# Folding the first MoE layer's norm gain into its router weights at the end of the mixer block

A Trainium2 kernel in raw Bass, reviewed for correctness before it was run.

## The reference

~~~python
import jax
import jax.numpy as jnp
from jax import lax
import numpy as np
D_MODEL = 1024
BATCH = 1
SEQ = 1024
DEPTH = 2
N_EVEN = (DEPTH + 1) // 2
N_ODD = DEPTH // 2
HEAD_DIM = 64
ATTN_HEADS = D_MODEL // (2 * HEAD_DIM)
ATTN_KV_HEADS = max(1, ATTN_HEADS // 4)
WINDOW = 128
ATTN_BLOCK = 128
SSM_D_INNER = D_MODEL // 2
SSM_HEAD_DIM = 64
SSM_HEADS = SSM_D_INNER // SSM_HEAD_DIM
SSM_GROUPS = 2
SSM_D_STATE = 128
SSM_CONV = 4
SSM_CHUNK = 128
SSM_CONV_CH = SSM_D_INNER + 2 * SSM_GROUPS * SSM_D_STATE
Q_COLS = ATTN_HEADS * HEAD_DIM
KV_COLS = ATTN_KV_HEADS * HEAD_DIM
MIX_WIDTH = Q_COLS + SSM_D_INNER
IN_COLS = Q_COLS + 2 * KV_COLS + SSM_D_INNER + SSM_CONV_CH + SSM_HEADS
CONV_CH = D_MODEL
CONV_KERNEL = 31
MOE_GROUPS = 4
MOE_EXPERTS_PER_GROUP = 8
MOE_EXPERTS = MOE_GROUPS * MOE_EXPERTS_PER_GROUP
MOE_TOP_K = 2
EXPERT_FF = D_MODEL // 2
MOE_BLOCK = 128
RMS_EPS = 1e-6
LN_EPS = 1e-5
kernel_name = 'hybrid_swa_ssd_conformer_hmoe'
def rms_norm(x, g):
    xf = x.astype(jnp.float32)
    y = xf * lax.rsqrt(jnp.mean(xf * xf, axis=-1, keepdims=True) + RMS_EPS)
    return (y * g.astype(jnp.float32)).astype(x.dtype)
def layer_norm(x, g, b):
    xf = x.astype(jnp.float32)
    mu = jnp.mean(xf, axis=-1, keepdims=True)
    var = jnp.mean(jnp.square(xf - mu), axis=-1, keepdims=True)
    y = (xf - mu) * lax.rsqrt(var + LN_EPS)
    return (y * g.astype(jnp.float32) + b.astype(jnp.float32)).astype(x.dtype)
def causal_depthwise_conv(x, w, b):
    k_width, ch = w.shape
    y = lax.conv_general_dilated(
        x, w[:, None, :].astype(x.dtype), window_strides=(1,), padding=[(k_width - 1, 0)],
        dimension_numbers=('NWC', 'WIO', 'NWC'), feature_group_count=ch)
    return y + b.astype(x.dtype)
def sliding_window_sink_attention(q, k, v, sinks):
    bsz, seq, n_heads, dh = q.shape
    n_kv = k.shape[2]
    rep = n_heads // n_kv
    blk = ATTN_BLOCK
    nb = seq // blk
    qb = q.reshape(bsz, nb, blk, n_kv, rep, dh)
    kb = k.reshape(bsz, nb, blk, n_kv, dh)
    vb = v.reshape(bsz, nb, blk, n_kv, dh)
    pad = ((0, 0), (1, 0), (0, 0), (0, 0), (0, 0))
    kk = jnp.concatenate([jnp.pad(kb, pad)[:, :-1], kb], axis=2)
    vv = jnp.concatenate([jnp.pad(vb, pad)[:, :-1], vb], axis=2)
    s = jnp.einsum('bnqkgd,bnskd->bnkgqs', qb, kk).astype(jnp.float32) * (dh ** -0.5)
    qi = jnp.arange(blk)[:, None]
    kj = jnp.arange(2 * blk)[None, :]
    rel = qi + blk - kj
    band = (rel >= 0) & (rel < WINDOW)
    real_key = (jnp.arange(nb)[:, None, None] > 0) | (kj >= blk)[None]
    mask = band[None] & real_key
    s = jnp.where(mask[None, :, None, None], s, -jnp.inf)
    sink = sinks.astype(jnp.float32).reshape(n_kv, rep)[None, None, :, :, None, None]
    m = jnp.maximum(jnp.max(s, axis=-1, keepdims=True), sink)
    p = jnp.exp(s - m)
    denom = jnp.sum(p, axis=-1, keepdims=True) + jnp.exp(sink - m)
    probs = (p / denom).astype(v.dtype)
    o = jnp.einsum('bnkgqs,bnskd->bnqkgd', probs, vv)
    return o.reshape(bsz, seq, n_heads * dh)
def ssd_chunked_scan(x, dt, a_coef, bm, cm):
    bsz, seq, n_heads, hp = x.shape
    n_groups, n_state = bm.shape[2], bm.shape[3]
    r = n_heads // n_groups
    lc = SSM_CHUNK
    nc = seq // lc
    xc = (x.astype(jnp.float32) * dt[..., None]).reshape(bsz, nc, lc, n_groups, r, hp)
    ac = (dt * a_coef).reshape(bsz, nc, lc, n_groups, r)
    bc = bm.astype(jnp.float32).reshape(bsz, nc, lc, n_groups, n_state)
    cc = cm.astype(jnp.float32).reshape(bsz, nc, lc, n_groups, n_state)
    a_cum = jnp.cumsum(ac, axis=2)
    seg = a_cum[:, :, :, None] - a_cum[:, :, None, :]
    tril = jnp.tril(jnp.ones((lc, lc), dtype=bool))[None, None, :, :, None, None]
    decay = jnp.exp(jnp.where(tril, seg, -jnp.inf))
    cb = jnp.einsum('bclgn,bcsgn->bclsg', cc, bc)
    y_diag = jnp.einsum('bclsgr,bcsgrp->bclgrp', cb[..., None] * decay, xc)
    decay_to_end = jnp.exp(a_cum[:, :, -1:] - a_cum)
    states = jnp.einsum('bclgn,bclgrp->bcgrpn', bc, decay_to_end[..., None] * xc)
    chunk_decay = jnp.exp(a_cum[:, :, -1])
    def step(h, inp):
        st, dec = inp
        return h * dec[..., None, None] + st, h
    h0 = jnp.zeros((bsz, n_groups, r, hp, n_state), jnp.float32)
    _, h_in = lax.scan(step, h0, (jnp.swapaxes(states, 0, 1), jnp.swapaxes(chunk_decay, 0, 1)))
    h_in = jnp.swapaxes(h_in, 0, 1)
    y_off = jnp.einsum('bclgn,bcgrpn->bclgrp', cc, h_in) * jnp.exp(a_cum)[..., None]
    return (y_diag + y_off).reshape(bsz, seq, n_heads, hp)
def mamba2_heads(z, xbc, dt, conv_w, conv_b, dt_bias, a_log, d_skip, out_norm_g):
    bsz, seq, _ = z.shape
    xbc = jax.nn.silu(causal_depthwise_conv(xbc, conv_w, conv_b))
    xs, bm, cm = jnp.split(xbc, [SSM_D_INNER, SSM_D_INNER + SSM_GROUPS * SSM_D_STATE], axis=-1)
    dt = jax.nn.softplus(dt.astype(jnp.float32) + dt_bias.astype(jnp.float32))
    a_coef = -jnp.exp(a_log.astype(jnp.float32))
    xh = xs.reshape(bsz, seq, SSM_HEADS, SSM_HEAD_DIM)
    y = ssd_chunked_scan(xh, dt, a_coef,
                         bm.reshape(bsz, seq, SSM_GROUPS, SSM_D_STATE),
                         cm.reshape(bsz, seq, SSM_GROUPS, SSM_D_STATE))
    y = y + d_skip.astype(jnp.float32)[:, None] * xh.astype(jnp.float32)
    y = y.reshape(bsz, seq, SSM_D_INNER) * jax.nn.silu(z.astype(jnp.float32))
    return rms_norm(y, out_norm_g).astype(z.dtype)
def attn_ssd_mixer(h, w_in, q_norm_g, k_norm_g, sinks, conv_w, conv_b, dt_bias, a_log, d_skip,
                   out_norm_g, w_out):
    bsz, seq, _ = h.shape
    proj = h @ w_in
    cuts = np.cumsum([Q_COLS, KV_COLS, KV_COLS, SSM_D_INNER, SSM_CONV_CH]).tolist()
    q, k, v, z, xbc, dt = jnp.split(proj, cuts, axis=-1)
    q = rms_norm(q.reshape(bsz, seq, ATTN_HEADS, HEAD_DIM), q_norm_g)
    k = rms_norm(k.reshape(bsz, seq, ATTN_KV_HEADS, HEAD_DIM), k_norm_g)
    v = v.reshape(bsz, seq, ATTN_KV_HEADS, HEAD_DIM)
    y_attn = sliding_window_sink_attention(q, k, v, sinks)
    y_ssm = mamba2_heads(z, xbc, dt, conv_w, conv_b, dt_bias, a_log, d_skip, out_norm_g)
    return jnp.concatenate([y_attn, y_ssm], axis=-1) @ w_out
def conformer_conv_module(h, w_pw1, b_pw1, w_dw, b_dw, ln_g, ln_b, w_pw2, b_pw2):
    u = h @ w_pw1 + b_pw1
    u = u[..., :CONV_CH] * jax.nn.sigmoid(u[..., CONV_CH:])
    u = causal_depthwise_conv(u, w_dw, b_dw)
    u = jax.nn.silu(layer_norm(u, ln_g, ln_b))
    return u @ w_pw2 + b_pw2
def hierarchical_moe(h, w_group, b_group, w_expert, b_expert, w_gate_up, w_down):
    bsz, seq, dm = h.shape
    n_tok = bsz * seq
    xt = h.reshape(n_tok, dm)
    g_logits = (xt @ w_group).astype(jnp.float32) + b_group.astype(jnp.float32)
    g_sel = jnp.argmax(g_logits, axis=-1)
    g_w = jnp.take_along_axis(jax.nn.softmax(g_logits, axis=-1), g_sel[:, None], axis=-1)[:, 0]
    e_all = (xt @ w_expert).astype(jnp.float32).reshape(n_tok, MOE_GROUPS, MOE_EXPERTS_PER_GROUP)
    e_all = e_all + b_expert.astype(jnp.float32)[None]
    e_logits = jnp.take_along_axis(e_all, g_sel[:, None, None], axis=1)[:, 0]
    top_v, top_i = lax.top_k(e_logits, MOE_TOP_K)
    gate = (g_w[:, None] * jax.nn.softmax(top_v, axis=-1)).reshape(-1)
    eid = (g_sel[:, None] * MOE_EXPERTS_PER_GROUP + top_i).reshape(-1)
    n_slots = n_tok * MOE_TOP_K
    tok = jnp.arange(n_slots) // MOE_TOP_K
    order = jnp.argsort(eid)
    eid_s, tok_s, gate_s = eid[order], tok[order], gate[order]
    counts = jnp.bincount(eid, length=MOE_EXPERTS)
    starts = jnp.cumsum(counts) - counts
    padded = (counts + MOE_BLOCK - 1) // MOE_BLOCK * MOE_BLOCK
    pends = jnp.cumsum(padded)
    pstarts = pends - padded
    row = pstarts[eid_s] + (jnp.arange(n_slots) - starts[eid_s])
    n_rows = n_slots + MOE_EXPERTS * MOE_BLOCK
    n_blocks = n_rows // MOE_BLOCK
    buf = jnp.zeros((n_rows, dm), h.dtype).at[row].set(xt[tok_s])
    block_expert = jnp.minimum(
        jnp.searchsorted(pends, jnp.arange(n_blocks) * MOE_BLOCK, side='right'), MOE_EXPERTS - 1)
    def expert_block(args):
        xb, e = args
        gu = xb @ w_gate_up[e]
        return (jax.nn.silu(gu[:, :EXPERT_FF]) * gu[:, EXPERT_FF:]) @ w_down[e]
    out = lax.map(expert_block, (buf.reshape(n_blocks, MOE_BLOCK, dm), block_expert))
    y_s = out.reshape(n_rows, dm)[row] * gate_s[:, None].astype(h.dtype)
    y = jnp.zeros((n_tok, dm), h.dtype).at[tok_s].add(y_s)
    return y.reshape(bsz, seq, dm)
def setup_inputs(seed: int = 0) -> dict:
    key = jax.random.key(seed)
    ks = iter(jax.random.split(key, 48))
    def nrm(shape, scale):
        return jax.random.normal(next(ks), shape, jnp.float32) * scale
    def gain(shape):
        return 1.0 + nrm(shape, 0.05)
    ne, no = N_EVEN, N_ODD
    u = jax.random.uniform(next(ks), (ne, SSM_HEADS), jnp.float32)
    dt0 = jnp.exp(u * (np.log(0.1) - np.log(0.001)) + np.log(0.001)).astype(jnp.float32)
    dt_bias = dt0 + jnp.log(-jnp.expm1(-dt0))
    a_log = jnp.log(jax.random.uniform(next(ks), (ne, SSM_HEADS), jnp.float32, 1.0, 16.0))
    return {
        'x': nrm((BATCH, SEQ, D_MODEL), 1.0),
        'mix_norm_g': gain((ne, D_MODEL)),
        'w_in': nrm((ne, D_MODEL, IN_COLS), D_MODEL ** -0.5),
        'q_norm_g': gain((ne, HEAD_DIM)),
        'k_norm_g': gain((ne, HEAD_DIM)),
        'attn_sinks': nrm((ne, ATTN_HEADS), 1.0),
        'ssm_conv_w': nrm((ne, SSM_CONV, SSM_CONV_CH), SSM_CONV ** -0.5),
        'ssm_conv_b': nrm((ne, SSM_CONV_CH), 0.02),
        'ssm_dt_bias': dt_bias,
        'ssm_a_log': a_log,
        'ssm_d': gain((ne, SSM_HEADS)),
        'ssm_out_norm_g': gain((ne, SSM_D_INNER)),
        'w_out': nrm((ne, MIX_WIDTH, D_MODEL), MIX_WIDTH ** -0.5),
        'conv_norm_g': gain((no, D_MODEL)),
        'conv_w_pw1': nrm((no, D_MODEL, 2 * CONV_CH), D_MODEL ** -0.5),
        'conv_b_pw1': nrm((no, 2 * CONV_CH), 0.02),
        'conv_w_dw': nrm((no, CONV_KERNEL, CONV_CH), CONV_KERNEL ** -0.5),
        'conv_b_dw': nrm((no, CONV_CH), 0.02),
        'conv_ln_g': gain((no, CONV_CH)),
        'conv_ln_b': nrm((no, CONV_CH), 0.02),
        'conv_w_pw2': nrm((no, CONV_CH, D_MODEL), CONV_CH ** -0.5),
        'conv_b_pw2': nrm((no, D_MODEL), 0.02),
        'moe_norm_g': gain((DEPTH, D_MODEL)),
        'moe_w_group': nrm((DEPTH, D_MODEL, MOE_GROUPS), D_MODEL ** -0.5),
        'moe_b_group': nrm((DEPTH, MOE_GROUPS), 0.01),
        'moe_w_expert': nrm((DEPTH, D_MODEL, MOE_EXPERTS), D_MODEL ** -0.5),
        'moe_b_expert': nrm((DEPTH, MOE_GROUPS, MOE_EXPERTS_PER_GROUP), 0.01),
        'moe_w_gate_up': nrm((DEPTH, MOE_EXPERTS, D_MODEL, 2 * EXPERT_FF), D_MODEL ** -0.5),
        'moe_w_down': nrm((DEPTH, MOE_EXPERTS, EXPERT_FF, D_MODEL), EXPERT_FF ** -0.5),
    }
def reference(x, mix_norm_g, w_in, q_norm_g, k_norm_g, attn_sinks, ssm_conv_w, ssm_conv_b,
              ssm_dt_bias, ssm_a_log, ssm_d, ssm_out_norm_g, w_out,
              conv_norm_g, conv_w_pw1, conv_b_pw1, conv_w_dw, conv_b_dw, conv_ln_g, conv_ln_b,
              conv_w_pw2, conv_b_pw2,
              moe_norm_g, moe_w_group, moe_b_group, moe_w_expert, moe_b_expert,
              moe_w_gate_up, moe_w_down):
    for layer in range(DEPTH):
        i = layer // 2
        if layer % 2 == 0:
            x = x + attn_ssd_mixer(rms_norm(x, mix_norm_g[i]), w_in[i], q_norm_g[i], k_norm_g[i],
                                   attn_sinks[i], ssm_conv_w[i], ssm_conv_b[i], ssm_dt_bias[i],
                                   ssm_a_log[i], ssm_d[i], ssm_out_norm_g[i], w_out[i])
        else:
            x = x + conformer_conv_module(rms_norm(x, conv_norm_g[i]), conv_w_pw1[i], conv_b_pw1[i],
                                          conv_w_dw[i], conv_b_dw[i], conv_ln_g[i], conv_ln_b[i],
                                          conv_w_pw2[i], conv_b_pw2[i])
        x = x + hierarchical_moe(rms_norm(x, moe_norm_g[layer]), moe_w_group[layer],
                                 moe_b_group[layer], moe_w_expert[layer], moe_b_expert[layer],
                                 moe_w_gate_up[layer], moe_w_down[layer])
    return x
_drawn_inputs = setup_inputs
def setup_inputs(seed=0):
    import zlib
    import numpy as np
    out = dict(_drawn_inputs(seed))
    spreads = {}
    factors = {'q_norm_g': 3.902,
     'k_norm_g': 2.784,
     'attn_sinks': 28.789,
     'conv_b_pw1': 2.983,
     'conv_ln_b': 4.027,
     'moe_b_group': 4.512,
     'moe_b_expert': 2.991,
     'conv_b_pw2': 2.735}
    for name, (base, spread) in spreads.items():
        noise = np.random.default_rng([zlib.crc32(name.encode()), seed]).standard_normal(out[name].shape)
        drawn = base * np.exp(spread * noise) if base else spread * noise
        out[name] = jnp.asarray(drawn.astype(out[name].dtype))
    for name, factor in factors.items():
        out[name] = (out[name] * factor).astype(out[name].dtype)
    return out
~~~

## The kernel before

This version passed the check below.

Parts that the change does not touch are left out, as marked.

~~~python
from contextlib import ExitStack
import math
import numpy as np
import concourse.bass as bass
import concourse.mybir as mybir
from concourse.alu_op_type import AluOpType as ALU
F32 = mybir.dt.float32
I32 = mybir.dt.int32
BF16 = mybir.dt.bfloat16
ACT = mybir.ActivationFunctionType
AX = mybir.AxisListType
P = 128
D = 1024
T = 1024
NT = T // P
KD = D // P
DH = 64
NH = 8
NKV = 2
NS = 8
DI = 512
CONV_CH = 1024
SCONV = 4
KC = CONV_CH // P
Q0, K0, DT0, Z0, X0 = 0, 512, 768, 776, 1288
IN_COLS = 2312
TAPS = 31
HALO = TAPS - 1
CT = D // P
NG, EG = 4, 8
NE = NG * EG
FF = 512
KF = FF // P
NR = NG + NE
NEG = -1.0e30
RMS_EPS = 1e-6
LN_EPS = 1e-5
MAX_OVER = NE
TB = 32
FIXED, FULL, LARGE = 2, 2, 14
XB, YB = 3, 6
TURNS, LAST_FULL = 12, 18
SQUARED_EARLY = 6
LOGITS_EARLY = (0, 3)
# ... lines 45 to 52 left out
CAP = capacities()
# ... lines 54 to 69 left out
def semaphores(nc, ctx, suffix=""):
# ... lines 71 to 82 left out
    def make(name):
        made.append(ctx.enter_context(nc.semaphore(name + suffix)))
        return made[-1]
    return make
class Trunk:
    def __init__(self, nc, ins, out):
        self.nc, self.i, self.out = nc, ins, out
    def build(self):
        nc = self.nc
        with ExitStack() as ctx:
            self.ctx = ctx
            sb = lambda name, shape, dt=F32: ctx.enter_context(nc.sbuf_tensor(name, shape, dt))
# ... lines 95 to 99 left out
            self.ps = ctx.enter_context(nc.psum_tensor("ps", [P, 8, 512], F32))
            self.rows_loaded = ctx.enter_context(nc.semaphore("rows_loaded"))
            self.router_loaded = ctx.enter_context(nc.semaphore("router_loaded"))
            self.w_loaded = [ctx.enter_context(nc.semaphore(f"w_loaded{p}_")) for p in range(2)]
            self.token_slot = nc.dram_tensor("token_slot", (MAX_OVER * P, 1), I32).ap()
            self.hbuf = nc.dram_tensor("h_rows", (T, D), F32).ap()
            self.ybuf = nc.dram_tensor("y_rows", (2 * T, D), F32).ap()
            self.dma_sems = [{n: ctx.enter_context(nc.semaphore(f"{n}_{layer}")) for n in (
# ... lines 108 to 125 left out
def first_down(k):
    return k.early_wd[:, :].rearrange("p (k n) -> p k n", k=KF)
def load_first_gate_up(k, sp, layer):
    sp.dma_start(first_gate_up(k), k.i["moe_w_gate_up"][layer, 0].rearrange("(p k) n -> p k n", p=P)).then_inc(k.dma_sems[layer]["gu_loaded0"], 16)
def load_first_down(k, sp, layer):
    sp.dma_start(first_down(k), k.i["moe_w_down"][layer, 0].rearrange("(p k) n -> p k n", p=P)).then_inc(k.dma_sems[layer]["wd_loaded0"], 16)
def conformer_w(k):
    return [k.early_wd[:, 2 * KD * P * n:2 * KD * P * (n + 1)].rearrange("p (a k n) -> p a k n", a=2, k=KD) for n in range(2)]
# ... lines 134 to 138 left out
def load_router(k, sp, n):
    I = k.i
    with k.nc.allow_non_contiguous_dma(reason="router weights and a gain by channel"):
        sp.dma_start(k.w_router[n][:, :, 0:NG], I["moe_w_group"][n].rearrange("(k p) n -> p k n", p=P)).then_inc(k.router_loaded, 16)
        sp.dma_start(k.w_router[n][:, :, NG:NR], I["moe_w_expert"][n].rearrange("(k p) n -> p k n", p=P)).then_inc(k.router_loaded, 16)
        sp.dma_start(k.g_moe[n][:], I["moe_norm_g"][n].rearrange("(k p) -> p k", p=P)).then_inc(k.router_loaded, 16)
        sp.dma_start(k.g_exp[n][:], I["moe_norm_g"][n].rearrange("(p k) -> p k", k=KD)).then_inc(k.router_loaded, 16)
        sp.dma_start(k.b_router[n][:, 0:NG], I["moe_b_group"][n].partition_broadcast(P)).then_inc(k.router_loaded, 16)
        sp.dma_start(k.b_router[n][:, NG:NR], I["moe_b_expert"][n].rearrange("g e -> (g e)").partition_broadcast(P)).then_inc(k.router_loaded, 16)
def mixer(k):
    nc, x, ident, upper, ones, mhalf, ps = k.nc, k.x, k.ident, k.upper, k.ones, k.mhalf, k.ps
    I = k.i
    G_IN, CONV_B, CONV_W, G_SSM, G_QK, ROWS = 0, 1, 2, 6, 7, 8
    with ExitStack() as ctx:
        sb = lambda name, shape, dt=F32: ctx.enter_context(nc.sbuf_tensor(name, shape, dt))
# ... lines 154 to 216 left out
        wo_loaded = sem("wo_loaded")
        consts, ident_ready, act_consts = sem("consts"), sem("ident_ready"), sem("act_consts")
        x_squared, rstd_ready, hn_ready, hT_ready = sem("x_squared"), sem("rstd_ready"), sem("hn_ready"), sem("hT_ready")
        hn_turned, qk_turned, q_projected, kv_projected = sem("hn_turned"), sem("qk_turned"), sem("q_proj"), sem("kv_proj")
        z_projected, x0_projected, x1_projected = sem("z_proj"), sem("x0_proj"), sem("x1_proj")
        xb_turned, cb_done, scored, rows_done, probs_turned = sem("xb_turned"), sem("cb_done"), sem("scored"), sem("rows_done"), sem("probs_turned")
        pv_done, y_done, y_turned, o_done = sem("pv_done"), sem("y_done"), sem("y_turned"), sem("o_done")
        q_out, kv_out, z_out, x0_out, x1_out = sem("q_out"), sem("kv_out"), sem("z_out"), sem("x0_out"), sem("x1_out")
        qT_ready, xb_out, cb_out, s_out, rows_out, pT_ready = sem("qT_ready"), sem("xb_out"), sem("cb_out"), sem("s_out"), sem("rows_out"), sem("pT_ready")
        pv_out, y_out, yT_ready, x_added = sem("pv_out"), sem("y_out"), sem("yT_ready"), sem("x_added")
        qk_squared, qk_summed, qk_rstd, qk_normed = sem("qk_squared"), sem("qk_summed"), sem("qk_rstd"), sem("qk_normed")
        maxed, sinkm_ready, probs_ready, esink_ready = sem("maxed"), sem("sinkm_ready"), sem("probs_ready"), sem("esink_ready")
        se_ready, den_ready, normed = sem("se_ready"), sem("den_ready"), sem("normed")
        t_dt_ready, soft_ready, dt_ready, a_ready = sem("t_dt_ready"), sem("soft_ready"), sem("dt_ready"), sem("a_ready")
        seg_ready, dec_ready, mt_ready, xde_ready = sem("seg_ready"), sem("dec_ready"), sem("mt_ready"), sem("xde_ready")
        conv_done, sx_ready, zs_ready = sem("conv_done"), sem("sx_ready"), sem("zs_ready")
        y2_ready, y_squared, y_rstd, ycat_ready = sem("y2_ready"), sem("y_squared"), sem("y_rstd"), sem("ycat_ready")
        halo_ready, s_masked = sem("halo_ready"), sem("s_masked")
        v_ready, mask_ready = sem("v_ready"), sem("mask_ready")
        dve_link, act_link, pool_link = sem("dve_link"), sem("act_link"), sem("pool_link")
        waited = sem("waited")
        tile_squared, tile_rstd = sem("tile_squared"), sem("tile_rstd")
        PJ0, PJ1, TR, S4, S5, B6, B7 = 0, 1, 2, 4, 5, 6, 7
        out_banks = lambda c: {NT - 2: (PJ1, PJ0), NT - 1: (B6, B7)}.get(c, (PJ1, B7)) if isinstance(c, int) else (PJ1, B7)
        def turns(eng, turn):
            turn(0, 0, True, True, 0)
            turn(1, 1, True, True, 0)
            with eng.Fori(1, NT // 2 - 1) as it:
                for p in range(2):
                    turn(it * 2 + p, p, True, True, it)
            turn(NT - 2, 0, True, False, NT // 2 - 1)
            turn(NT - 1, 1, False, False, NT // 2 - 1)
        block = ctx.enter_context(nc.Block())
        @block.sync
        def _(sp):
            tiles = I["x"].rearrange("b (c p) d -> p (b c) d", p=P)
            w = I["w_in"].rearrange("a (k p) n -> p (a k) n", p=P)
            sp.dma_start(x[:, 0, :], tiles[:, 0, :]).then_inc(x0_loaded, 16)
            sp.dma_start(w_in[:, :, Q0:K0], w[:, :, 0:512]).then_inc(wq_loaded, 16)
            sp.dma_start(w_in[:, :, K0:DT0], w[:, :, 512:768]).then_inc(wkv_loaded, 16)
# ... lines 257 to 272 left out
        def _(pool):
            link = Link(pool, pool_link)
            pool.memset(ident[:], 0.0).then_inc(consts, 1)
            pool.memset(upper[:], 1.0).then_inc(consts, 1)
            pool.memset(mhalf[:], -0.5).then_inc(consts, 1)
            pool.memset(mask[:], 0.0).then_inc(consts, 1)
            pool.wait_ge(consts, 4)
            pool.affine_select(out=ident[:], in_=ident[:], compare_op=ALU.not_equal, fill=1.0, base=0,
                               pattern=[[-1, P]], channel_multiplier=1).then_inc(ident_ready, 1)
            pool.affine_select(out=upper[:], in_=upper[:], compare_op=ALU.is_ge, fill=0.0, base=0,
                               pattern=[[1, P]], channel_multiplier=-1).then_inc(consts, 1)
            pool.memset(ones[:], 1.0).then_inc(consts, 1)
            pool.memset(state[:], 0.0).then_inc(consts, 1)
            pool.memset(kT[:], 0.0).then_inc(consts, 1)
            def rstd_of(n0, n1):
                link(pool.tensor_scalar(ss[:, n0:n1], ss[:, n0:n1], 1.0 / D, RMS_EPS, ALU.mult, ALU.add))
                pool.tensor_tensor(rstd[:, n0:n1], ss[:, n0:n1], mhalf[:, n0:n1], ALU.pow).then_inc(rstd_ready, 1)
            pool.wait_ge(x_squared, 1)
            rstd_of(0, 1)
            pool.memset(v[:], 0.0).then_inc(consts, 1)
            pool.memset(cb[:], 0.0).then_inc(consts, 1)
            aff = dict(fill=NEG, base=0, pattern=[[-1, P]], channel_multiplier=1)
            pool.affine_select(out=mask[:, 0, 0:P], in_=mask[:, 0, 0:P], compare_op=ALU.is_ge, **aff).then_inc(consts, 1)
            pool.affine_select(out=mask[:, 1, P:2 * P], in_=mask[:, 1, P:2 * P], compare_op=ALU.is_ge, **aff).then_inc(consts, 1)
            pool.memset(mask[:, 0, P:2 * P], NEG).then_inc(consts, 1)
            seen = dict(fill=NEG, base=0, pattern=[[1, P]], channel_multiplier=-1)
            pool.affine_select(out=mask[:, 1, 0:P], in_=mask[:, 1, 0:P], compare_op=ALU.is_gt, **seen).then_inc(consts, 1)
            pool.wait_ge(consts, 14)
            pool.wait_ge(small_loaded, 16 * 4)
            pool.wait_ge(act_consts, 1)
# ... lines 303 to 338 left out
                    qk_rstd_and_dt(c + 1)
                    pool.wait_ge(rows_done, c + 1)
                    dt_and_rows(c + 1, 1 - p)
                    pool.wait_ge(pv_done, c + 1)
                    take_wait()
                    pool.tensor_copy(v[:, 1 - p, :], kvd[:, P:2 * P]).then_inc(v_ready, 1)
                if p == 0:
                    pool.wait_ge(s_out, 2 * c + 2)
                    take_wait()
                    pool.tensor_copy(mask[:, 0, P:2 * P], mask[:, 1, 0:P]).then_inc(mask_ready, 1)
                pool.wait_ge(y_squared, c + 1)
                take_wait()
                link(pool.tensor_scalar(y_r[:], y_ss[:], 1.0 / DI, RMS_EPS, ALU.mult, ALU.add))
                pool.tensor_tensor(y_r[:], y_r[:], mhalf[:, 0:1], ALU.pow).then_inc(y_rstd, 1)
                if nxt:
                    assert link.n == TURN_LINKS_POOL, link.n
            TURN_LINKS_POOL = 3
            turns(pool, turn)
            pool.wait_ge(tile_squared, SQUARED_EARLY)
            link(pool.tensor_scalar(k.m_ss[:, 0:SQUARED_EARLY], k.m_ss[:, 0:SQUARED_EARLY], 1.0 / D, RMS_EPS, ALU.mult, ALU.add))
            pool.tensor_tensor(k.m_rstd[:, 0:SQUARED_EARLY], k.m_ss[:, 0:SQUARED_EARLY], mhalf[:, 0:SQUARED_EARLY], ALU.pow).then_inc(tile_rstd, 1)
        @block.scalar
        def _(act):
            for row, name, n in ((G_IN, "mix_norm_g", 1), (CONV_B, "ssm_conv_b", 1)):
                act.dma_start(rows[row:row + 1, :], I[name]).then_inc(rows_loaded, 16)
            act.dma_start(rows[CONV_W:CONV_W + SCONV, :], I["ssm_conv_w"][0]).then_inc(rows_loaded, 16)
            for n in range(2):
                act.dma_start(rows[G_SSM:G_SSM + 1, DI * n:DI * n + DI], I["ssm_out_norm_g"]).then_inc(rows_loaded, 16)
                act.dma_start(rows[G_QK:G_QK + 1, DH * n:DH * n + DH], I["q_norm_g"]).then_inc(rows_loaded, 16)
                act.dma_start(rows[G_QK:G_QK + 1, P + DH * n:P + DH * n + DH], I["k_norm_g"]).then_inc(rows_loaded, 16)
            cb_flat = sx[:, :, :].rearrange("p k t -> p (k t)")
            def square(i):
                if i:
                    act.wait_ge(x_squared, i)
                act.activation(cb_flat, x[:, i, :], ACT.Square, accum_out=ss[:, i:i + 1]).then_inc(x_squared, 1)
            act.wait_ge(x0_loaded, 16)
            square(0)
            for dst, name in ((sinks, "attn_sinks"), (dt_bias, "ssm_dt_bias"), (a_coef, "ssm_a_log"), (d_skip, "ssm_d")):
                act.dma_start(dst[:], I[name][0, :].partition_broadcast(P)).then_inc(small_loaded, 16)
            def q_evacuate(c):
                act.wait_ge(q_projected, c + 1)
                if not (isinstance(c, int) and c == 0):
                    act.wait_ge(qk_turned, c)
                act.activation(q_raw[:], ps[:, PJ0, :], ACT.Copy).then_inc(q_out, 1)
                act.wait_ge(q_out, c + 1)
                if not (isinstance(c, int) and c < 2):
                    act.wait_ge(ycat_ready, c - 1)
                act.activation(sq_q, q_raw[:], ACT.Square).then_inc(qk_squared, 1)
            def kv_evacuate(c):
                act.wait_ge(kv_projected, c + 1)
                if not (isinstance(c, int) and c == 0):
                    act.wait_ge(v_ready, c)
                    act.wait_ge(dt_ready, c)
                act.activation(kvd[:], ps[:, PJ1, 0:264], ACT.Copy).then_inc(kv_out, 1)
                act.wait_ge(kv_out, c + 1)
                if not (isinstance(c, int) and c == 0):
                    act.wait_ge(qk_turned, c)
                act.activation(sq_k, kvd[:, 0:P], ACT.Square).then_inc(qk_squared, 1)
# ... lines 397 to 399 left out
            def x_evacuate(c, p, half):
                done, out = (x0_projected, x0_out) if half == 0 else (x1_projected, x1_out)
                bank = PJ1 if half == 0 else PJ0
                act.wait_ge(done, c + 1)
                if not (isinstance(c, int) and c == 0):
                    act.wait_ge(halo_ready, c)
                act.activation(cb[:, 4 * half:4 * half + 4, SCONV - 1:], ps[:, bank, :].rearrange("p (k t) -> p k t", k=4),
# ... lines 407 to 412 left out
            def silus(c, p):
                act.wait_ge(z_out, c + 1)
                if not (isinstance(c, int) and c == 0):
                    act.wait_ge(y2_ready, c)
                act.activation(zs[:], z[:], ACT.Silu).then_inc(zs_ready, 1)
                act.wait_ge(conv_done, 32 * (c + 1))
                if not (isinstance(c, int) and c == 0):
                    act.wait_ge(y_done, c)
                act.activation(sx[:, :, :], cv[:], ACT.Silu).then_inc(sx_ready, 1)
# ... lines 422 to 430 left out
            z_evacuate(0)
            act.wait_ge(consts, 14)
            x_evacuate(0, 0, 0)
            act.wait_ge(x_loaded, 16)
# ... lines 435 to 479 left out
            for i in range(SQUARED_EARLY):
                if i:
                    act.wait_ge(tile_squared, i)
                act.activation(cv[:, :, :].rearrange("p k t -> p (k t)"), x[:, i, :], ACT.Square, accum_out=k.m_ss[:, i:i + 1]).then_inc(tile_squared, 1)
        @block.vector
        def _(dve):
# ... lines 486 to 538 left out
            BEFORE, TURN = 0, 15
# ... lines 540 to 640 left out
        def _(pe):
# ... lines 642 to 676 left out
            project_x(0, 0, 1, PJ0, x1_projected)
            pe.wait_ge(consts, 14)
            def scores(c, g):
                for h in range(4 * g, 4 * g + 4):
# ... lines 681 to 709 left out
            def turn(c, p, nxt, nxt2, it):
# ... lines 711 to 789 left out
                mm.then_inc(y_done, 1)
                if not nxt:
                    project_part(c - 1, 1 - p, 1, 4, KD)
                if nxt:
                    pe.wait_ge(z_out, c + 2)
                    project_x(c + 1, 1 - p, 1, PJ0, x1_projected)
                    pe.wait_ge(x0_out, c + 2)
                if not first:
                    if nxt:
                        pe.wait_ge(y_out, c + 1)
# ... lines 800 to 811 left out
def moe(k, layer):
    nc, x, ident, upper, ones, mhalf, ps, I = k.nc, k.x, k.ident, k.upper, k.ones, k.mhalf, k.ps, k.i
    PAD = 1 << 16
    EARLY = LOGITS_EARLY[layer]
    w_router, b_router, g_moe, gates = k.w_router[layer], k.b_router[layer], k.g_moe[layer], k.gates
    g_exp = k.g_exp[layer]
    blocks_of = [(q, tl) for q in range(NE) for tl in range(CAP[q] // TB)]
    first_of = [next(n for n, b in enumerate(blocks_of) if b[0] == q) for q in range(NE)]
    last_of = [first_of[q] + CAP[q] // TB - 1 for q in range(NE)]
    NB = len(blocks_of)
    NSORT = NE - FIXED
    OVER = (NE - 1) % 3
    with ExitStack() as ctx:
        sb = lambda name, shape, dt=F32: ctx.enter_context(nc.sbuf_tensor(f"{name}{layer}", shape, dt))
        sem = semaphores(nc, ctx, str(layer))
        wgu12, wd12 = sb("wgu", [P, 2, KD, 2 * FF]), sb("wd", [P, 2, KF, D])
        wgu = [first_gate_up(k), wgu12[:, 0, :, :], wgu12[:, 1, :, :]]
# ... lines 829 to 849 left out
        L = k.logits
# ... lines 851 to 864 left out
        E, W = early([P, NT, NE], 1), early([P, NT, NE], 1)
        M = early([P, 2, NT, NE], 1)
# ... lines 867 to 882 left out
        V = early([P, 2 * NT, NE])
        R = early([P, 2 * NT, P])
# ... lines 885 to 891 left out
        cap_e, excess = early([P, NE], 1), early([P, NE], 1)
        extra, incl, shift, oe = behind[3], behind[4], behind[5], sb("oe", [P, MAX_OVER])
        one_row = behind[6]
        pos, posf = sb("pos", [P, 2 * NT], I32), sb("posf", [P, 2 * NT])
        xg = sb("xg", [P, XB, D])
        sg = sb("sg", [P, 2, P])
        hh = sb("hh", [P, 2, P])
        hhT = sb("hhT", [P, 2, P])
        y = sb("my", [P, YB, D // 4])
        over_y = R[:, 0:NT, :].rearrange("p n t -> p (n t)")
        over_hh = R[:, NT:NT + KF, :]
        over_sg = R[:, NT + KF:2 * NT, :].rearrange("p n t -> p (n t)")
        over_slot = sb("over_slot", [P, 1], I32)
        over_h = sb("over_h", [P, 1])
        over_ih = sb("over_ih", [P, 1], I32)
        squared, rstd_ready, h_ready, x_turned, x_copied = sem("m_squared"), sem("m_rstd_ready"), sem("m_h_ready"), sem("m_turned"), sem("m_copied")
        h_stored = [sem(f"h_stored{n}_") for n in range(2)]
        h_rows = k.hbuf.rearrange("(p n) d -> p n d", n=NT)
        scaled, routed, consts = sem("m_scaled"), sem("m_routed"), sem("m_consts")
        ge_in, ge_out, ex_in, ex_out = sem("ge_in"), sem("ge_out"), sem("ex_in"), sem("ex_out")
        both_ready, ranked, rows_ready, tabled = sem("both_ready"), sem("ranked"), sem("rows_ready"), sem("tabled")
        tab_ready, spread, h_index, y_index, order_ready = sem("tab_ready"), sem("spread"), sem("h_index"), sem("y_index"), sem("order_ready")
        fold_ready, chosen, v_ready = sem("fold_ready"), sem("chosen"), sem("m_v_ready")
        over_ready, padded, table_made = sem("over_ready"), sem("padded"), k.dma_sems[layer]["table_made"]
        dve_link, pool_link = sem("m_dve_link"), sem("m_pool_link")
        gu_loaded = [k.dma_sems[layer]["gu_loaded0"]] + [sem(f"gu_loaded{p}_") for p in range(1, 3)]
        wd_loaded = [k.dma_sems[layer]["wd_loaded0"]] + [sem(f"wd_loaded{p}_") for p in range(1, 3)]
        zeroed = sem("zeroed")
        gathered = [k.dma_sems[layer][f"gathered{n}"] for n in range(XB)]
        stored = [k.dma_sems[layer][f"stored{n}"] for n in range(YB)]
        turned, xT_ready, gu_done, silu_ready, hh_ready = sem("e_turned"), sem("xT_ready"), sem("gu_done"), sem("silu_ready"), sem("hh_ready")
        hhT_ready, d_done, y_ready = sem("hhT_ready"), sem("d_done"), sem("e_y_ready")
        o_gathered, o_stored = k.dma_sems[layer]["over_gathered"], k.dma_sems[layer]["over_stored"]
        o_idx, o_index, o_turned, o_xT, o_gu, o_silu, o_hh, o_d, o_y, o_w = (sem(n) for n in (
            "o_idx", "o_index", "o_turned", "o_xT", "o_gu", "o_silu", "o_hh", "o_d", "o_y", "o_w"))
        waited, sp_waited = sem("e_waited"), sem("sp_waited")
        if layer == 1:
            y_loaded = [sem(f"y_loaded{i}_") for i in range(NT)]
            x_sum, out_done = sem("x_sum"), sem("out_done")
        w_gu = I["moe_w_gate_up"][layer].rearrange("e (p k) n -> e p k n", p=P)
        w_down = I["moe_w_down"][layer].rearrange("e (p k) n -> e p k n", p=P)
        y_quarters = k.ybuf.rearrange("t (g n) -> (t g) n", g=4)
        LOGITS, TABLE, RANKS, TOTALS, SPREAD = 4, 5, 6, 7, 0
        TRN, GU, Y = 0, 2, 6
        GATE, UP, DOWN = 2, 3, 4
# ... lines 937 to 947 left out
        def _(sp):
            sp.wait_ge(consts, 1)
            sp.dma_start(k.token_slot.rearrange("(p n) a -> p (n a)", p=P), pad[:]).then_inc(padded, 16)
            load_down(sp, 1, 1)
# ... lines 952 to 955 left out
            for q in range(FIXED, NE):
# ... lines 957 to 966 left out
                load_down(sp, e, q % 3)
            if layer == 0:
                load_conformer_rows(k, sp)
                sp.wait_ge(d_done, last_of[NE - 2] + 1)
# ... lines 971 to 985 left out
            turns_over(sp, over)
            if layer == 1:
                for i in range(NT):
                    for j in range(2):
# ... lines 990 to 995 left out
        def _(act):
# ... lines 997 to 1001 left out
            for i in range(NT):
                if i == SQUARED_EARLY:
                    act.wait_ge(rstd_ready, 1)
                if i >= 4 and i % 2 == 0:
                    act.wait_ge(h_stored[i // 2 % 2], 16 * (i // 4))
                act.activation(h[:, i % 4, :].rearrange("q (k p) -> q k p", k=KD), x[:, i, :].rearrange("q (p k) -> q k p", k=KD),
# ... lines 1008 to 1023 left out
                    act.wait_ge(hh_ready, n - 1)
                act.activation(sg[:, n % 2, :], ps[:, GU + n % 2, 0:P], ACT.Silu).then_inc(silu_ready, 1)
                if n >= 1:
                    y_evacuate(n - 1)
            y_evacuate(NB - 1)
            def over(j):
                act.wait_ge(o_gu, j + 1)
                act.activation(over_sg, ps[:, GATE, :], ACT.Silu).then_inc(o_silu, 1)
                act.wait_ge(o_d, j + 1)
                for half in range(2):
                    act.activation(over_y[:, 512 * half:512 * half + 512], ps[:, DOWN + half, :], ACT.Copy).then_inc(o_y, 1)
            act.wait_ge(over_ready, 1)
            turns_over(act, over)
        @block.gpsimd
        def _(pool):
            link = Link(pool, pool_link)
            pool.memset(pad[:], PAD).then_inc(consts, 1)
            pool.memset(xg[:], 0.0).then_inc(zeroed, 1)
            if not EARLY:
                pool.wait_ge(k.router_loaded, 16 * 6 * (layer + 1))
                pool.tensor_tensor(w_router[:, :, :], w_router[:, :, :], g_moe[:, :].unsqueeze(2).to_broadcast([P, KD, NR]), ALU.mult).then_inc(scaled, 1)
            late = slice(SQUARED_EARLY, NT)
            pool.wait_ge(squared, NT - SQUARED_EARLY)
            link(pool.tensor_scalar(ss[:, late], ss[:, late], 1.0 / D, RMS_EPS, ALU.mult, ALU.add))
            pool.tensor_tensor(rstd[:, late], ss[:, late], mhalf[:, late], ALU.pow).then_inc(rstd_ready, 1)
            link(pool.memset(strict[:], 1.0))
            link(pool.memset(one_row[:], 1.0))
            link(pool.memset(scan_mask[:], 1.0))
            link(pool.memset(scan_mask[:, :, 0:1], 0.0))
            link(pool.memset(both[:, :, 0:1], 0.0))
            link(pool.affine_select(out=strict[:], in_=strict[:], compare_op=ALU.is_gt, fill=0.0, base=0,
                                    pattern=[[1, P]], channel_multiplier=-1))
            link(pool.iota(iota_i[:], [[1, P]], base=0, channel_multiplier=0))
            link(pool.iota(slot_ids[:], [[T, 2], [1, NT]], base=0, channel_multiplier=NT))
            link(pool.tensor_copy(eid[:], iota_i[:, 0:NE]))
            link(pool.tensor_copy(place[:, 0:FIXED], iota_i[:, 0:FIXED]))
            link(pool.iota(iota_i[:], [[TB // 2, 2], [TB, P // TB], [1, TB // 2]], base=0, channel_multiplier=0))
            link(pool.tensor_copy(pos_row[:], iota_i[:]))
            link(pool.tensor_copy(slot_next[:], slot_ids[:].rearrange("p j i -> p (j i)")))
# ... lines 1063 to 1072 left out
            link(pool.tensor_scalar(quarter[:], quarter[:], 4.0, None, ALU.subtract))
            pool.tensor_scalar(desc[:], eid[:], -1.0, float(NE), ALU.mult, ALU.add).then_inc(consts, 1)
            last_h, last_y, last_slot = pool.to_reg(T - 1), pool.to_reg(8 * T - 1), pool.to_reg(MAX_OVER * P - 1)
            last_row = pool.to_reg(2 * T - 1)
# ... lines 1077 to 1104 left out
            for q in range(NE):
                for n in range(first_of[q], last_of[q] + 1):
                    scatter(n)
                    if n == first_of[q] and q + 1 + XB < NE:
                        pool.wait_ge(turned, q + 2)
                        pool.wait_ge(gathered[(q + 1) % XB], 16 * ((q + 1) // XB + 1))
# ... lines 1111 to 1125 left out
                                        in_=over_y, in_offset=None, bounds_check=last_row,
                                        oob_is_err=False).then_inc(o_stored, 16)
            turns_over(pool, over)
        @block.tensor
        def _(pe):
            def turn_x(i):
                if i - EARLY >= 2:
                    pe.wait_ge(x_copied, 2 * (i - EARLY) - 2)
                for j in range(KD):
                    mm = pe.transpose(ps[:, 2 * (i % 2) + j // 4, (j % 4) * P:(j % 4 + 1) * P], x[:, i, j * P:(j + 1) * P], ident[:])
                mm.then_inc(x_turned, 1)
            def route(i):
                pe.wait_ge(x_copied, 2 * (i - EARLY) + 2)
                for j in range(KD):
                    mm = pe.matmul(ps[:, LOGITS, i * NR:(i + 1) * NR], xT[:, i % 2, j, :], w_router[:, j, :], start=(j == 0), stop=(j == KD - 1))
                mm.then_inc(routed, 1)
            for i in range(EARLY, NT):
                turn_x(i)
                if i == 1 and not EARLY:
                    pe.wait_ge(scaled, 1)
                if i > EARLY:
                    route(i - 1)
            route(NT - 1)
            pe.wait_ge(both_ready, 1)
            pe.wait_ge(consts, 2)
            pe.matmul(ps[:, TOTALS, 0:NE * (NT + 1)], ones[:], both[:].rearrange("p e i -> p (e i)"), start=True, stop=True).then_inc(ranked, 1)
            pe.matmul(ps[:, RANKS, 0:NE * NT].rearrange("p (e i) -> p e i", i=NT), strict[:], both[:, :, 1:NT + 1], start=True, stop=True).then_inc(ranked, 1)
            pe.wait_ge(v_ready, 1)
            for n in range(2 * NT):
                if n % NT == 0:
                    pe.wait_ge(rows_ready, n // NT + 1)
                g = n % 4
                mm = pe.matmul(ps[NE * g:NE * g + NE, TABLE, 0:P], V[:, n, :], R[:, n, :], start=(n < 4), stop=(n >= 2 * NT - 4))
            mm.then_inc(tabled, 1)
            pe.wait_ge(tab_ready, 1)
            pe.matmul(ps[:, SPREAD, 0:FIXED], tabT[:], fold[:, 0:FIXED], start=True, stop=True).then_inc(spread, 1)
            pe.wait_ge(tab_ready, 3)
            pe.wait_ge(fold_ready, 1)
# ... lines 1164 to 1206 left out
            for n in range(NB):
                q, tl = blocks_of[n]
                gate_up(n)
                if n >= 1:
                    down(n - 1)
                if tl == 0 and q + 1 < NE:
                    turn_expert(q + 1)
            down(NB - 1)
# ... lines 1215 to 1234 left out
        def _(dve):
            link = Link(dve, dve_link)
            tt, ts, stt = dve.tensor_tensor, dve.tensor_scalar, dve.scalar_tensor_tensor
            for i in range(EARLY, NT):
                dve.wait_ge(x_turned, i - EARLY + 1)
                for half in range(2):
                    dve.tensor_copy(xT[:, i % 2, 4 * half:4 * half + 4, :], ps[:, 2 * (i % 2) + half, :].rearrange("p (k t) -> p k t", k=4)).then_inc(x_copied, 1)
# ... lines 1242 to 1244 left out
            in_slots = lambda ap, n: ap.unsqueeze(1).to_broadcast([P, 2 * NT, n])
            dve.wait_ge(consts, 2)
            dve.wait_ge(rstd_ready, 1)
            if EARLY:
                tt(L[:, 0:EARLY, :], L[:, 0:EARLY, :], rstd[:, 0:EARLY].unsqueeze(2).to_broadcast([P, EARLY, NR]), ALU.mult).then_inc(dve_link, 1)
                link.n += 1
            dve.wait_ge(routed, NT - EARLY)
            link(tt(L[:, EARLY:NT, :], ps[:, LOGITS, EARLY * NR:NT * NR].rearrange("p (i n) -> p i n", i=NT - EARLY),
                    rstd[:, EARLY:NT].unsqueeze(2).to_broadcast([P, NT - EARLY, NR]), ALU.mult))
            link(tt(L[:], L[:], in_tiles(b_router[:], NR), ALU.add))
            G = L[:, :, 0:NG]
            link(dve.tensor_reduce(gm[:], G, AX.X, ALU.max))
# ... lines 1257 to 1260 left out
            link(tt(go[:], go[:], by_group(wm[:]), ALU.is_equal))
            link(tt(E[:].rearrange("p i (e g) -> p i e g", g=NG), L[:, :, NG:NR].rearrange("p i (g e) -> p i e g", g=NG),
                    go[:].unsqueeze(2).to_broadcast([P, NT, EG, NG]), ALU.mult))
            link(dve.tensor_reduce(in_group[:], E[:].rearrange("p i (e g) -> p i e g", g=NG), AX.X, ALU.add))
# ... lines 1265 to 1418 left out
C_GAIN, C_BA, C_BG, C_BDW, C_LNG, C_LNB, C_ROWS = TAPS, TAPS + 1, TAPS + 2, TAPS + 3, TAPS + 4, TAPS + 5, TAPS + 6
def load_conformer_rows(k, sp):
    I = k.i
# ... lines 1422 to 1426 left out
def conformer(k):
    nc, x, ident, mhalf, ps, I = k.nc, k.x, k.ident, k.mhalf, k.ps, k.i
    HALF = T // 2
    HT = NT // 2
    HS = 15
    STREAM = T // 2
    PAIRS = 16
    UNIT_AT = ([(0, 0)] + [(c, h) for c in range(1, CT - 2) for h in range(2)]
               + [(CT - 2, 0), (CT - 1, 0), (CT - 2, 1), (CT - 1, 1), (0, 1)])
    UNITS = len(UNIT_AT)
    PIECES = ([(0, 0, STREAM // 2)] + [(c, 0, STREAM) for c in range(1, CT - 2)]
              + [(CT - 2, 0, STREAM // 2), (CT - 1, 0, STREAM // 2)]
              + [(c, STREAM // 2, STREAM) for c in (CT - 2, CT - 1, 0)])
    FIRST_HALF_PIECES = CT
    NP = len(PIECES)
    ADDED_OF = {n: 4 if PIECES[n][2] - PIECES[n][1] == STREAM else 3 for n in range(NP) if n not in (FIRST_HALF_PIECES - 1, NP - 1)}
    ADDED = max(ADDED_OF.values())
# ... lines 1444 to 1450 left out
    VISITS = visit_of[-1] + 1
    channels_of = [UNIT_AT[visit_of.index(v)][0] for v in range(VISITS)]
    units_to = [max(n for n in range(UNITS) if visit_of[n] == v) + 1 for v in range(VISITS)]
    with ExitStack() as ctx:
        sb = lambda name, shape, dt=F32: ctx.enter_context(nc.sbuf_tensor(name, shape, dt))
# ... lines 1456 to 1492 left out
        EARLY = LOGITS_EARLY[1]
# ... lines 1494 to 1498 left out
        BACK, R_TURN, R_LOGITS = 0, 2, 3
        PARAM = 3
# ... lines 1501 to 1645 left out
        def _(act):
# ... lines 1647 to 1699 left out
            PRODUCTS_BEHIND = {1: 0, 3: 1, 5: 2, 8: 3, 10: 4, 12: 5, 14: 6}
            SQUARES_BEHIND = {HT: (0, 1), HT + 1: (2, 3), HT + 2: (4,), HT + 3: (5,)}
# ... lines 1702 to 1727 left out
            for i in range(HT, NT):
                normalise(i)
                silu(i)
                for t in SQUARES_BEHIND[i]:
                    act.wait_ge(x_added, 2 * t + 2)
                    if t:
                        act.wait_ge(tile_squared, t)
                    act.activation(prod[:, 1, :], x[:, t, :], ACT.Square, accum_out=k.m_ss[:, t:t + 1]).then_inc(tile_squared, 1)
        @block.gpsimd
        def _(pool):
# ... lines 1738 to 1753 left out
            ROWS_AT = {(FIRST_HALF_PIECES, 0): (0, 1), (FIRST_HALF_PIECES + 1, 0): (2,), (FIRST_HALF_PIECES + 1, 2): (3,)}
            for n in added_pieces:
                c, k0, k1 = PIECES[n]
                for m in range(added_taps(n)):
# ... lines 1758 to 1764 left out
                    pool.dma_start(conv[:, c, 2 * k0:2 * k1], prod[:, m, 0:2 * (k1 - k0)], accum_op=ALU.add).then_inc(added, 16)
            pool.wait_ge(k.router_loaded, 16 * 6 * 2)
            pool.tensor_tensor(w_router[:, :, :], w_router[:, :, :], g_moe[:, :].unsqueeze(2).to_broadcast([P, KD, NR]), ALU.mult).then_inc(r_scaled, 1)
            for i in range(HT, NT):
                layer_norm_row(i)
            pool.wait_ge(tile_squared, SQUARED_EARLY)
            link(pool.tensor_scalar(k.m_ss[:, 0:SQUARED_EARLY], k.m_ss[:, 0:SQUARED_EARLY], 1.0 / D, RMS_EPS, ALU.mult, ALU.add))
            pool.tensor_tensor(k.m_rstd[:, 0:SQUARED_EARLY], k.m_ss[:, 0:SQUARED_EARLY], mhalf[:, 0:SQUARED_EARLY], ALU.pow).then_inc(tile_rstd, 1)
        @block.vector
        def _(dve):
# ... lines 1775 to 1808 left out
            GATE_AT = {(0, 30): 1, (6, 10): 13, (7, 6): 14, (7, 30): 15}
            for n in range(1, CT - 2):
                GATE_AT[n, 20], GATE_AT[n, 40] = 2 * n + 1, 2 * n + 2
            STATS_AT = {(8, 4): 0, (8, 24): 1, (9, 22): 2, (10, 8): 3}
            ADD_AT = {(9, 2): (0, 0), (9, 19): (0, 1), (9, 36): (1, 0), (10, 4): (1, 1), (10, 22): (2, 0), (10, 42): (2, 1)}
            KEEP_AT = {(9, 40): (0, 0), (10, 6): (0, 1)}
# ... lines 1815 to 1885 left out
            for i in range(HT, NT):
# ... lines 1887 to 1892 left out
                if i == HT + 2:
                    dve.wait_ge(r_done, EARLY)
                    dve.tensor_copy(k.logits[:, 0:EARLY, :].rearrange("p i n -> p (i n)"), ps[:, R_LOGITS, 0:EARLY * NR]).then_inc(r_kept, 1)
INPUTS = ["x", "mix_norm_g", "w_in", "q_norm_g", "k_norm_g", "attn_sinks", "ssm_conv_w", "ssm_conv_b",
          "ssm_dt_bias", "ssm_a_log", "ssm_d", "ssm_out_norm_g", "w_out", "conv_norm_g", "conv_w_pw1",
# ... lines 1898 to 1900 left out
def kernel(**inputs):
# ... lines 1902 to 1905 left out
    for name in INPUTS:
        a = np.ascontiguousarray(inputs[name])
        arrays[f"in_{name}"] = a
        aps[name] = nc.dram_tensor(f"in_{name}", a.shape, mybir.dt.from_np(a.dtype), kind="ExternalInput").ap()
    out = nc.dram_tensor("out", (1, T, D), F32, kind="ExternalOutput").ap()
# ... lines 1911 to 1914 left out
~~~

## The change

The first MoE layer's router weights are multiplied by that layer's RMS-norm gain before the router matmuls. The change moves this multiply from the start of the MoE block to the tail of the Pool engine's work in the mixer block, where the weights and gain have long been loaded. The MoE block then needs neither the Pool instruction nor the TensorE wait before its first router matmul. Layer 1 already does this in the conformer, so both MoE layers now enter with scaled router weights.

~~~diff
--- before.py
+++ after.py
@@ -234,9 +234,9 @@
         halo_ready, s_masked = sem("halo_ready"), sem("s_masked")
         v_ready, mask_ready = sem("v_ready"), sem("mask_ready")
         dve_link, act_link, pool_link = sem("dve_link"), sem("act_link"), sem("pool_link")
         waited = sem("waited")
-        tile_squared, tile_rstd = sem("tile_squared"), sem("tile_rstd")
+        tile_squared, tile_rstd, router_scaled = sem("tile_squared"), sem("tile_rstd"), sem("router_scaled")
         PJ0, PJ1, TR, S4, S5, B6, B7 = 0, 1, 2, 4, 5, 6, 7
         out_banks = lambda c: {NT - 2: (PJ1, PJ0), NT - 1: (B6, B7)}.get(c, (PJ1, B7)) if isinstance(c, int) else (PJ1, B7)
         def turns(eng, turn):
             turn(0, 0, True, True, 0)
@@ -353,8 +353,10 @@
                 if nxt:
                     assert link.n == TURN_LINKS_POOL, link.n
             TURN_LINKS_POOL = 3
             turns(pool, turn)
+            pool.wait_ge(k.router_loaded, 16 * 6)
+            pool.tensor_tensor(k.w_router[0][:, :, :], k.w_router[0][:, :, :], k.g_moe[0][:, :].unsqueeze(2).to_broadcast([P, KD, NR]), ALU.mult).then_inc(router_scaled, 1)
             pool.wait_ge(tile_squared, SQUARED_EARLY)
             link(pool.tensor_scalar(k.m_ss[:, 0:SQUARED_EARLY], k.m_ss[:, 0:SQUARED_EARLY], 1.0 / D, RMS_EPS, ALU.mult, ALU.add))
             pool.tensor_tensor(k.m_rstd[:, 0:SQUARED_EARLY], k.m_ss[:, 0:SQUARED_EARLY], mhalf[:, 0:SQUARED_EARLY], ALU.pow).then_inc(tile_rstd, 1)
         @block.scalar
@@ -906,9 +908,9 @@
         over_ih = sb("over_ih", [P, 1], I32)
         squared, rstd_ready, h_ready, x_turned, x_copied = sem("m_squared"), sem("m_rstd_ready"), sem("m_h_ready"), sem("m_turned"), sem("m_copied")
         h_stored = [sem(f"h_stored{n}_") for n in range(2)]
         h_rows = k.hbuf.rearrange("(p n) d -> p n d", n=NT)
-        scaled, routed, consts = sem("m_scaled"), sem("m_routed"), sem("m_consts")
+        routed, consts = sem("m_routed"), sem("m_consts")
         ge_in, ge_out, ex_in, ex_out = sem("ge_in"), sem("ge_out"), sem("ex_in"), sem("ex_out")
         both_ready, ranked, rows_ready, tabled = sem("both_ready"), sem("ranked"), sem("rows_ready"), sem("tabled")
         tab_ready, spread, h_index, y_index, order_ready = sem("tab_ready"), sem("spread"), sem("h_index"), sem("y_index"), sem("order_ready")
         fold_ready, chosen, v_ready = sem("fold_ready"), sem("chosen"), sem("m_v_ready")
@@ -1038,11 +1040,8 @@
         def _(pool):
             link = Link(pool, pool_link)
             pool.memset(pad[:], PAD).then_inc(consts, 1)
             pool.memset(xg[:], 0.0).then_inc(zeroed, 1)
-            if not EARLY:
-                pool.wait_ge(k.router_loaded, 16 * 6 * (layer + 1))
-                pool.tensor_tensor(w_router[:, :, :], w_router[:, :, :], g_moe[:, :].unsqueeze(2).to_broadcast([P, KD, NR]), ALU.mult).then_inc(scaled, 1)
             late = slice(SQUARED_EARLY, NT)
             pool.wait_ge(squared, NT - SQUARED_EARLY)
             link(pool.tensor_scalar(ss[:, late], ss[:, late], 1.0 / D, RMS_EPS, ALU.mult, ALU.add))
             pool.tensor_tensor(rstd[:, late], ss[:, late], mhalf[:, late], ALU.pow).then_inc(rstd_ready, 1)
@@ -1140,10 +1139,8 @@
                     mm = pe.matmul(ps[:, LOGITS, i * NR:(i + 1) * NR], xT[:, i % 2, j, :], w_router[:, j, :], start=(j == 0), stop=(j == KD - 1))
                 mm.then_inc(routed, 1)
             for i in range(EARLY, NT):
                 turn_x(i)
-                if i == 1 and not EARLY:
-                    pe.wait_ge(scaled, 1)
                 if i > EARLY:
                     route(i - 1)
             route(NT - 1)
             pe.wait_ge(both_ready, 1)
~~~

## The check

The check is the build for the chip, then a run in the instruction-level simulator with its race detector on. The run must end, and the outputs must be finite and agree with the reference within bounds. The ways it can end:

A. it passes
B. a data race: two accesses to the same memory (SBUF, PSUM or DRAM) that nothing orders, a PSUM bank conflict among them
C. a semaphore race: a wait that different increments can meet, or an increment or clear that is not ordered with a wait and can change what the wait sees
D. deadlock or hang: instructions wait on each other for ever, whether the build finds the cycle, the simulator stops, or the run times out
E. NaN or inf turns up in an output or on the way
F. wrong values: finite, but they differ from the reference by more than the check allows
G. a read of memory that was never written or still holds another tile's data, or an access out of bounds
H. the build refuses the kernel: no space, an operand or instruction that the hardware rules do not allow, or a check of the builder such as low-precision accumulation
I. the chip stops the program with an error

## The review, before the run

**Order of the scaled weights, Pool write to PE read.** This is the main risk. `pe.wait_ge(scaled, 1)` is removed, and nothing waits on `router_scaled` in the code shown. The write to `k.w_router[0]` is in the mixer's `nc.Block()`, while the matmuls of `route(i)` are in the MoE block. Only the end of the mixer block can order them, in the code shown.

The unchanged code already relies on that boundary for a Pool result. Pool writes `k.m_rstd[:, 0:SQUARED_EARLY]` as its last mixer instruction, incrementing `tile_rstd`, a semaphore local to the mixer. The MoE scalar engine waits on `rstd_ready` only at `i == SQUARED_EARLY`, so its first six tiles have no wait of their own on that write. PE's first `turn_x` likewise reads `x`, last written by the mixer's DVE, with no wait shown. The new write comes before the `m_rstd` write on the same engine, so the same boundary covers it.

**Order of the load, DMA to Pool.** `load_router` issues six DMAs of 16 each, and the new wait is `16 * 6 = 96`. The old wait for layer 0 was also 96. The conformer waits for 192, so layer 1's load accounts for the second 96.

If layer 1's load could have counted toward the wait for 96, the earlier version had the same fault at a later point. Moving the wait earlier only separates it further from that load.

**Deadlock.** The wait hangs if `load_router(k, sp, 0)` is issued in the MoE block rather than the mixer, and that call is in omitted lines. `router_loaded` lives on the trunk, and the helper takes `k, sp, n` like the `load_first_*` helpers. Both fit a load issued in an earlier block. Any position in the mixer's sync stream is safe if that stream does not depend on Pool's tail. After `turns(pool, turn)` Pool produces only this result and `m_rstd`. This is the place that deserves the least trust.

**Other readers of the router load.** `b_router[0]` is read by DVE in the MoE block. It used to be covered through Pool's wait, `scaled`, PE and `routed`. Now Pool's wait in the mixer plus the block boundary covers it. Layer 1 is a precedent: Pool waits in the conformer, and no wait on the load is shown before DVE reads `b_router` in `moe(k, 1)`. `g_exp[0]` has the same cover.

**Ordering that `scaled` gave by accident.** It also implied that the `pad` and `xg` memsets had been issued. `pad` is guarded by `sp.wait_ge(consts, 1)`, and `xg` has its own `zeroed`. The ones/strict matmuls wait for `consts` 2. Layer 1 already ran without `scaled`, because `EARLY` is 3 there, so the rest of the MoE block does not need it.

**Scaled exactly once.** Layer 0 is scaled in the mixer and layer 1 in the conformer. The MoE multiply is gone, and `LOGITS_EARLY = (0, 3)` means it served only layer 0. No other mixer code shown reads `k.w_router[0]`.

**Link counts.** The new multiply does not go through `link`, and it stands after `turns`. The assertion `link.n == TURN_LINKS_POOL` and the later `link` values are unchanged. The next Pool instructions touch `m_ss` and `m_rstd`, not the router tiles.

**Semaphores.** The mixer gains one and each MoE gains back one. The mixer has roughly 85, plus a few dozen on the trunk, well below the 256 the Trainium skill's overview gives per core. `router_scaled` rises once and is released with the block, just like `tile_rstd`.

**Operands and numerics.** It is the same Pool `tensor_tensor`, with the same in-place output, broadcast and SBUF-only fp32 operands. The product is identical. No tile, PSUM bank or address changes.

**Names.** `scaled` is used in MoE only at the removed places shown. A leftover use in omitted lines would fail the build, but this is unlikely.

Chances: A 92%, B 2%, C 1%, D 3%, E 0%, F 0.5%, G 0.5%, H 1%, I 0%.
Forecast: A.

## The result

The version passed the check. It also gave the right result on a Trainium2 chip.

## Which parts matter

Each of these was run through the same check:

- the change without its part at lines 357 to 357 (from `pool.wait_ge(tile_squared, SQUARED_EARLY)`) of the kernel before: failed with a data race ("RaceCondition: Single-core race (core 0) / READ(w_router) without proper synchronization with prior op WRITE(w_router) that updates router_loaded to 16, but this READ only waited on router_loaded >= 0. The prior op is SDMA packets on HWDGE queue of SP (qSPDynamicHW) engines 0,1,2,3,4,5,6,7,8,9,10,11,12,13,14,15 (#12 on engine 0). / Prior Instruction I-64 :  SP DMACopy out=[dt.float32@w_router_set:[[288, 128], [36, 8], [1, 4]]] in=[dt.float32@in_moe_w_group_set:[[4, 128], [512, 8], [1, 4]]] queue=qSPDynamicHW mode=Copy oob_is_err=True cce_op=AluOpType.byp")
- the change without its part at lines 910 to 910 (from `scaled, routed, consts = sem("m_scaled"), sem("m_routed"), sem("m_cons`) of the kernel before: passed the check

## Why

The version passed, so the account below says what carries the order once the MoE block's own wait is gone.

**Router DMAs to the first router matmul.** Layer 0's six loads raise `router_loaded` by 16 each, and the moved wait is `pool.wait_ge(k.router_loaded, 16 * 6)`, which is 96. This is the full sum for layer 0. Layer 1's loads raise the same semaphore, but the check reported no race on this wait, so all six have landed when Pool goes on. The Trainium skill's DMA page says that only the full increment means all data has landed.

The run without the inserted Pool lines decides how much this wait matters. It failed with a data race on `w_router`: the read "only waited on router_loaded >= 0", against an SP DMA from `moe_w_group`. The message as printed does not name the reader. For layer 0's weights, the only readers shown in that version are the matmuls of `route(i)`.

The end of the mixer block therefore does not order the loads by itself. Some wait that covers the loads must come before the read, whether in the mixer or, as in the kernel before, in the MoE block; in this version the mixer's is the one shown. Deleting the MoE lines as mere clean-up would have raced.

**Pool's product to TensorE.** Nothing shown waits on `router_scaled`. The multiply is in the mixer's block and `pe.matmul(ps[:, LOGITS, ...], ..., w_router[:, j, :], ...)` is in the MoE block, after `pe.wait_ge(scaled, 1)` was removed. The race detector reported nothing, and the matmuls read exactly what Pool writes, so something orders them. The block boundary is the only candidate in the code shown, and how it would do so is not printed; a wait on the later `tile_rstd` in omitted mixer lines is not excluded. The `m_rstd` result, which Pool writes last in the mixer, already left the block for the scalar engine's first six tiles with no wait shown.

**Bias and second gain.** `b_router` and `g_exp` come from the same six loads and raise the same semaphore. The DVE read of `b_router` was once ordered through Pool's MoE wait, then `scaled`, then `routed`; the reader of `g_exp` is in lines left out. Now the mixer's wait and the boundary stand for that chain, and the pass reports no race on them.

**Liveness.** If the load had been issued only in the MoE block, Pool would have stood at 96 in the mixer for ever. The `load_router` call is in lines left out, but the run ended, so the loads come in time.

**Scaled once.** `LOGITS_EARLY = (0, 3)` means that `if not EARLY` held only for layer 0. That layer's multiply is now in the mixer, and layer 1's is still in the conformer. Keeping both copies for layer 0 would apply the gain twice (not run). Keeping the wait but dropping the multiply would leave it out (not run).

**Neighbours on Pool.** The next Pool instructions touch `k.m_ss` and `k.m_rstd`, not the router tiles. The multiply bypasses `link` and stands after `turns`, so the assertion on `TURN_LINKS_POOL` sees the same count.

**The semaphore name.** With `scaled` still declared in the MoE block, the check passed too. Removing the declaration is tidying and carries no order.

**Not settled.** The failing run lacked the wait and the multiply together, so their parts are not separated. Whether `.then_inc(router_scaled, 1)` is needed was not run. No timing is shown.

## On a chip

The result line says that the version also gave the right result on a Trainium2 chip, so its values are confirmed there beyond the simulator. How many times it ran, and whether the moved multiply saves time, nothing shown tells.

## The review in hindsight

The forecast was right. The deciding step was the argument that "Only the end of the mixer block can order them", backed by `m_rstd`, a Pool result that already crosses that boundary.

A second good step was the note that "Pool's wait in the mixer plus the block boundary covers it" for `b_router`. The failing run bears out its first half for `w_router`: without the mixer's wait and multiply, the boundary did not order the loads.

One weakness is real. Under "Order of the load, DMA to Pool" the review counts 96 and then turns to whether layer 1's load could interfere. It never says that the moved wait is now the only thing ordering the DMAs before PE's read. It names the position of `load_router` as the least trusted place, as a hang risk. The removed line `pool.wait_ge(k.router_loaded, 16 * 6 * (layer + 1))` showed that Pool's wait served the DMAs as well as the multiply.

## What to carry to other kernels

When a preparatory instruction moves to an earlier block, list everything its old wait covered, including other tiles loaded on the same semaphore, and check that the wait moves with it. A block boundary that carries an engine's finished write need not carry an outstanding DMA: here the version without the moved Pool lines raced on the loaded weights.
